# Transposed attention-times-value products with a turn back before combining, and the attention phase's slot budget

A Trainium2 kernel in Tile, reviewed for correctness before it was run.

## The reference

~~~python
import jax, jax.numpy as jnp
from jax import lax
import numpy as np
D_MODEL = 1024
BATCH = 1
SEQ = 512
DEPTH = 2
N_MIXERS = 2
N_A_LAYERS = (DEPTH + 1) // 2
N_B_LAYERS = DEPTH // 2
RMS_EPS = 1e-6
NEG_INF = -1e30
A_GROUPS = ((128, 1), (512, 4), (2048, 16))
A_N_GROUPS = len(A_GROUPS)
A_HEADS = 16
A_HEAD_DIM = D_MODEL // A_HEADS
A_WIDTH = A_HEADS * A_HEAD_DIM
A_IN_WIDTH = A_N_GROUPS * 3 * A_WIDTH
ROPE_THETA = 10000.0
B_HEADS = 4
B_KEY_DIM = D_MODEL // 2 // B_HEADS
B_VAL_DIM = D_MODEL // B_HEADS
B_QK_WIDTH = B_HEADS * B_KEY_DIM
B_V_WIDTH = B_HEADS * B_VAL_DIM
B_GATE_RANK = 16
B_GATE_TAU = 16.0
B_CHUNK = 64
B_IN_WIDTH = 2 * B_QK_WIDTH + 2 * B_V_WIDTH + 2 * B_GATE_RANK
FFN_HIDDEN = -(-8 * D_MODEL // (3 * 256)) * 256
kernel_name = "hybrid_dilated_attn_gla_encoder"
def rms_norm(x, gain):
    xf = x.astype(jnp.float32)
    y = xf * lax.rsqrt(jnp.mean(xf * xf, axis=-1, keepdims=True) + RMS_EPS)
    return (y * gain.astype(jnp.float32)).astype(x.dtype)
def rope(x, positions):
    half = x.shape[-1] // 2
    inv_freq = ROPE_THETA ** (-jnp.arange(half, dtype=jnp.float32) / half)
    ang = positions.astype(jnp.float32)[:, None] * inv_freq[None, :]
    cos = jnp.cos(ang)[:, None, :]
    sin = jnp.sin(ang)[:, None, :]
    xf = x.astype(jnp.float32)
    x1, x2 = xf[..., :half], xf[..., half:]
    return jnp.concatenate([x1 * cos - x2 * sin, x2 * cos + x1 * sin], axis=-1).astype(x.dtype)
def dilated_window_attention(q, k, v, window, dilation):
    bsz, seq, nh, dh = q.shape
    half = window // (2 * dilation)
    L = seq // dilation
    nb = -(-L // half)
    Lp = nb * half
    def to_phase(t):
        t = t.reshape(bsz, L, dilation, nh, dh)
        return jnp.moveaxis(t, 2, 1).reshape(bsz * dilation, L, nh, dh)
    n = bsz * dilation
    qp = jnp.pad(to_phase(q), ((0, 0), (0, Lp - L), (0, 0), (0, 0))).reshape(n, nb, half, nh, dh)
    def key_blocks(t):
        t = jnp.pad(to_phase(t), ((0, 0), (half, Lp - L + half), (0, 0), (0, 0)))
        t = t.reshape(n, nb + 2, half, nh, dh)
        return jnp.concatenate([t[:, :-2], t[:, 1:-1], t[:, 2:]], axis=2)
    kb = key_blocks(k)
    vb = key_blocks(v)
    tq = jnp.arange(nb)[:, None] * half + jnp.arange(half)[None, :]
    tk = jnp.arange(nb)[:, None] * half + jnp.arange(3 * half)[None, :] - half
    dist = tk[:, None, :] - tq[:, :, None]
    valid = (tk[:, None, :] >= 0) & (tk[:, None, :] < L) & (jnp.abs(dist) <= half)
    scores = jnp.einsum("nbqhd,nbkhd->nbhqk", qp.astype(jnp.float32), kb.astype(jnp.float32)) * (dh ** -0.5)
    scores = jnp.where(valid[None, :, None], scores, NEG_INF)
    m = jnp.max(scores, axis=-1, keepdims=True)
    p = jnp.exp(scores - m)
    l = jnp.sum(p, axis=-1)
    o = jnp.einsum("nbhqk,nbkhd->nbqhd", p, vb.astype(jnp.float32))
    o = o / jnp.moveaxis(l, 2, 3)[..., None]
    lse = jnp.moveaxis(m[..., 0] + jnp.log(l), 2, 3)
    def from_phase(t):
        rest = t.shape[4:]
        t = t.reshape(bsz, dilation, Lp, nh, *rest)[:, :, :L]
        return jnp.moveaxis(t, 1, 2).reshape(bsz, seq, nh, *rest)
    return from_phase(o), from_phase(lse)
def dilated_attention_mixer(h, w_in, q_gain, k_gain, w_out, positions):
    bsz, seq, _ = h.shape
    qkv = (h @ w_in).reshape(bsz, seq, A_N_GROUPS, 3, A_HEADS, A_HEAD_DIM)
    outs, lses = [], []
    for g, (window, dilation) in enumerate(A_GROUPS):
        q = rope(rms_norm(qkv[:, :, g, 0], q_gain[g]), positions)
        k = rope(rms_norm(qkv[:, :, g, 1], k_gain[g]), positions)
        v = qkv[:, :, g, 2]
        o, lse = dilated_window_attention(q, k, v, window, dilation)
        outs.append(o)
        lses.append(lse)
    alpha = jax.nn.softmax(jnp.stack(lses, axis=0), axis=0)
    out = jnp.sum(alpha[..., None] * jnp.stack(outs, axis=0), axis=0)
    return out.reshape(bsz, seq, A_WIDTH).astype(h.dtype) @ w_out
def gla_chunk(q, k, v, log_a, strict):
    bsz, nh, seq, dk = q.shape
    dv = v.shape[-1]
    nc = seq // B_CHUNK
    q = q.astype(jnp.float32).reshape(bsz, nh, nc, B_CHUNK, dk)
    k = k.astype(jnp.float32).reshape(bsz, nh, nc, B_CHUNK, dk)
    v = v.astype(jnp.float32).reshape(bsz, nh, nc, B_CHUNK, dv)
    b = jnp.cumsum(log_a.astype(jnp.float32).reshape(bsz, nh, nc, B_CHUNK, dk), axis=3)
    b_last = b[..., -1:, :]
    q_t = q * jnp.exp(b)
    k_t = k * jnp.exp(-b)
    k_end = k * jnp.exp(b_last - b)
    mask = jnp.tril(jnp.ones((B_CHUNK, B_CHUNK), dtype=bool), k=-1 if strict else 0)
    attn = jnp.where(mask, jnp.einsum("bhncd,bhnsd->bhncs", q_t, k_t), 0.0)
    o_intra = jnp.einsum("bhncs,bhnse->bhnce", attn, v)
    chunk_kv = jnp.einsum("bhncd,bhnce->bhnde", k_end, v)
    decay = jnp.exp(b_last[..., 0, :])
    def step(state, inp):
        kv_n, dec_n = inp
        return dec_n[..., None] * state + kv_n, state
    init = jnp.zeros((bsz, nh, dk, dv), jnp.float32)
    _, s_in = lax.scan(step, init, (jnp.moveaxis(chunk_kv, 2, 0), jnp.moveaxis(decay, 2, 0)))
    s_in = jnp.moveaxis(s_in, 0, 2)
    o_inter = jnp.einsum("bhncd,bhnde->bhnce", q_t, s_in)
    return (o_intra + o_inter).reshape(bsz, nh, seq, dv)
def _heads(t, nh):
    bsz, seq, _ = t.shape
    return t.reshape(bsz, seq, nh, -1).transpose(0, 2, 1, 3)
def gla_mixer(h, w_in, w_gate_f, bias_gate_f, w_gate_b, bias_gate_b, out_gain, w_out):
    bsz, seq, _ = h.shape
    proj = h @ w_in
    cuts = np.cumsum([B_QK_WIDTH, B_QK_WIDTH, B_V_WIDTH, B_V_WIDTH, B_GATE_RANK]).tolist()
    q, k, v, r, zf, zb = jnp.split(proj, cuts, axis=-1)
    q = _heads(q, B_HEADS) * (B_KEY_DIM ** -0.5)
    k = _heads(k, B_HEADS)
    v = _heads(v, B_HEADS)
    log_af = jax.nn.log_sigmoid((zf @ w_gate_f + bias_gate_f).astype(jnp.float32)) / B_GATE_TAU
    log_ab = jax.nn.log_sigmoid((zb @ w_gate_b + bias_gate_b).astype(jnp.float32)) / B_GATE_TAU
    log_af = _heads(log_af, B_HEADS)
    log_ab = _heads(log_ab, B_HEADS)
    o_f = gla_chunk(q, k, v, log_af, strict=False)
    flip = lambda t: jnp.flip(t, axis=2)
    o_b = flip(gla_chunk(flip(q), flip(k), flip(v), flip(log_ab), strict=True))
    o = (o_f + o_b).transpose(0, 2, 1, 3)
    o = rms_norm(o, out_gain).reshape(bsz, seq, B_V_WIDTH)
    o = o * jax.nn.silu(r.astype(jnp.float32))
    return o.astype(h.dtype) @ w_out
def swiglu(h, w_gate_up, w_down):
    g, u = jnp.split(h @ w_gate_up, 2, axis=-1)
    return (jax.nn.silu(g) * u) @ w_down
def setup_inputs(seed: int = 0) -> dict:
    key = jax.random.key(seed)
    ks = jax.random.split(key, 16)
    def nrm(k, shape, scale):
        return jax.random.normal(k, shape, jnp.float32) * scale
    return {
        "x": nrm(ks[0], (BATCH, SEQ, D_MODEL), 1.0),
        "attn_norm": 1.0 + nrm(ks[1], (DEPTH, D_MODEL), 0.02),
        "ffn_norm": 1.0 + nrm(ks[2], (DEPTH, D_MODEL), 0.02),
        "a_w_in": nrm(ks[3], (N_A_LAYERS, D_MODEL, A_IN_WIDTH), D_MODEL ** -0.5),
        "a_q_norm": 1.0 + nrm(ks[4], (N_A_LAYERS, A_N_GROUPS, A_HEAD_DIM), 0.02),
        "a_k_norm": 1.0 + nrm(ks[5], (N_A_LAYERS, A_N_GROUPS, A_HEAD_DIM), 0.02),
        "a_w_out": nrm(ks[6], (N_A_LAYERS, A_WIDTH, D_MODEL), A_WIDTH ** -0.5),
        "b_w_in": nrm(ks[7], (N_B_LAYERS, D_MODEL, B_IN_WIDTH), D_MODEL ** -0.5),
        "b_w_gate_f": nrm(ks[8], (N_B_LAYERS, B_GATE_RANK, B_QK_WIDTH), B_GATE_RANK ** -0.5),
        "b_gate_bias_f": nrm(ks[9], (N_B_LAYERS, B_QK_WIDTH), 0.1),
        "b_w_gate_b": nrm(ks[10], (N_B_LAYERS, B_GATE_RANK, B_QK_WIDTH), B_GATE_RANK ** -0.5),
        "b_gate_bias_b": nrm(ks[11], (N_B_LAYERS, B_QK_WIDTH), 0.1),
        "b_out_norm": 1.0 + nrm(ks[12], (N_B_LAYERS, B_HEADS, B_VAL_DIM), 0.02),
        "b_w_out": nrm(ks[13], (N_B_LAYERS, B_V_WIDTH, D_MODEL), B_V_WIDTH ** -0.5),
        "ffn_w_gate_up": nrm(ks[14], (DEPTH, D_MODEL, 2 * FFN_HIDDEN), D_MODEL ** -0.5),
        "ffn_w_down": nrm(ks[15], (DEPTH, FFN_HIDDEN, D_MODEL), FFN_HIDDEN ** -0.5),
    }
def reference(x, attn_norm, ffn_norm, a_w_in, a_q_norm, a_k_norm, a_w_out, b_w_in, b_w_gate_f, b_gate_bias_f, b_w_gate_b, b_gate_bias_b, b_out_norm, b_w_out, ffn_w_gate_up, ffn_w_down):
    positions = jnp.arange(x.shape[1])
    h = x
    for i in range(DEPTH):
        j = i // N_MIXERS
        hn = rms_norm(h, attn_norm[i])
        if i % N_MIXERS == 0:
            mix = dilated_attention_mixer(hn, a_w_in[j], a_q_norm[j], a_k_norm[j], a_w_out[j], positions)
        else:
            mix = gla_mixer(hn, b_w_in[j], b_w_gate_f[j], b_gate_bias_f[j], b_w_gate_b[j], b_gate_bias_b[j], b_out_norm[j], b_w_out[j])
        h = h + mix.astype(h.dtype)
        h = h + swiglu(rms_norm(h, ffn_norm[i]), ffn_w_gate_up[i], ffn_w_down[i]).astype(h.dtype)
    return h
_drawn_inputs = setup_inputs
def setup_inputs(seed=0):
    import zlib
    import numpy as np
    out = dict(_drawn_inputs(seed))
    spreads = {}
    factors = {'a_q_norm': 8.0,
     'a_k_norm': 8.0,
     'b_gate_bias_f': 3.728,
     'b_gate_bias_b': 3.617,
     'b_out_norm': 5.823}
    for name, (base, spread) in spreads.items():
        noise = np.random.default_rng([zlib.crc32(name.encode()), seed]).standard_normal(out[name].shape)
        drawn = base * np.exp(spread * noise) if base else spread * noise
        out[name] = __import__('jax').numpy.asarray(drawn.astype(out[name].dtype))
    for name, factor in factors.items():
        out[name] = (out[name] * factor).astype(out[name].dtype)
    return out
~~~

## The kernel before

This version passed the check below.

Parts that the change does not touch are left out, as marked.

~~~python
import math
from contextlib import ExitStack, contextmanager
from functools import partial
import numpy as np
import concourse.bacc as _bacc
import concourse.bass as bass
import concourse.tile as tile
from concourse import mybir
from concourse.bass_utils import run_bass_kernel_spmd
from concourse.masks import make_identity
F32 = mybir.dt.float32
F32R = mybir.dt.float32r
AF = mybir.ActivationFunctionType
ALU = mybir.AluOpType
AX = mybir.AxisListType
PSUM = bass.MemoryType.PSUM
DRAM = bass.MemoryType.DRAM
P = 128
D = 1024
S = 512
KT = D // P
NT = S // P
HEADS = 16
HD = 64
HID = 2816
NH = HID // P
EPS = 1e-6
BIG = 1e30
B_HEADS = 4
DV = 256
TAU = 16.0
AHEAD = 100
OUT = 300
class Trunk:
    def __init__(self, ctx, tc, ins):
        self.tc = tc
        self.nc = tc.nc
        self.ins = ins
        base = ctx.enter_context(tc.tile_pool(name="base", bufs=1))
        self.pools = {tag: (base, n) for tag, n in self.BASE.items()}
        self.ps = ctx.enter_context(tc.tile_pool(name="ps", bufs=1, space=PSUM))
        self.dr = ctx.enter_context(tc.tile_pool(name="dr", bufs=1, space=DRAM))
        self.n = 0
    BASE = {"xs": 16, "h": 8, "wf": 2, "wh": 3, "wl": 3, "R": 1, "acc": 1, "sq": 1,
            "cols": 1, "ident": 1, "ones": 1, "eps": 1}
    ATTN = {"qk": 20, "v": 8, "zs": 4, "wa": 4, "wb": 2, "sm": 3, "pt": 4, "ob": 2, "on": 2, "ao": 4,
            "tab": 2, "masks": 1, "ms": 1, "Rc": 1, "ebias": 1, "mst": 1,
            "qv": 2, "qr": 2, "qtmp": 2, "st": 2, "t2": 2, "stn": 2, "st0": 2, "mw": 2, "mL": 5}
    FFN = {"Rc": 4, "wB": 2, "a": NH - KT}
    MIX = {"wA": 4, "sh": 4, "sl": 4, "g": 7}
    GLA = {"qk": 8, "r": 8, "v": 8, "wg": 1, "z": 1, "rs": 2, "A": 2, "qs": 6, "kT": 6, "e": 4, "y": 1, "c": 1, "wa": 4,
           "state": 6, "later": 1, "reset": 1, "Rc": 1, "mid": 2, "full": 4}
    PBUFS = {"pp": 4, "s": 2, "t": 1, "o": 1}
    @contextmanager
    def phase(self, name, bufs):
        outer = self.pools
        with self.tc.tile_pool(name=name, bufs=1, reuse_waits="tile") as pool:
            self.pools = {**outer, **{tag: (pool, n) for tag, n in bufs.items()}}
            yield
        self.pools = outer
    def t(self, tag, shape=(P, S), dt=F32):
        self.n += 1
        pool, bufs = self.pools[tag]
        return pool.tile(list(shape), dt, tag=tag, name=f"{tag}_{self.n}", bufs=bufs)
    def p(self, tag, shape=(P, S)):
        self.n += 1
        return self.ps.tile(list(shape), F32, tag=tag, name=f"p{tag}_{self.n}",
                            bufs=self.PBUFS[tag])
    def consts(self):
        nc, t = self.nc, self.t
        self.cols = t("cols", (P, 48))
        nc.sync.dma_start(self.cols, self.ins["cols"])
        self.ident = t("ident", (P, P))
        make_identity(nc, self.ident)
        nc.scalar.preload_act_table_set("natural_log_exp_and_others")
        self.eps = t("eps", (P, 1))
        nc.vector.memset(self.eps, EPS)
        self.ones = t("ones", (P, P), F32R)
        nc.vector.memset(self.ones.bitcast(F32), 1.0)
    def split(self, src, shape, tag_h, tag_l):
        nc = self.nc
        hi = self.t(tag_h, shape, F32R)
        lo = self.t(tag_l, shape, F32R)
        nc.scalar.activation(hi, src, AF.Copy)
        self.low = nc.vector.tensor_sub(lo, src, hi.bitcast(F32))
        return hi, lo
    def weight(self, dram, cols):
        with self.tc.high_priority(offset=AHEAD):
            wf = self.t("wf", (P, cols))
            self.nc.sync.dma_start(wf, dram)
            return self.split(wf, (P, cols), "wh", "wl")
    def mm3(self, out, wh, wl, xh, xl, start, stop):
        mm = self.nc.tensor.matmul
        mm(out, lhsT=wh, rhs=xh, start=start, stop=False)
        mm(out, lhsT=wh, rhs=xl, start=False, stop=False)
        self.multiplied = mm(out, lhsT=wl, rhs=xh, start=False, stop=stop)
    def rsqrt_small(self, out, v, tmp):
        nc = self.nc
        nc.scalar.activation(out, v, AF.Ln)
        nc.scalar.activation(out, out, AF.Exp, scale=-0.5)
        nc.vector.tensor_mul(tmp, out, out)
        nc.vector.tensor_mul(tmp, tmp, v)
        nc.vector.tensor_scalar(tmp, tmp, -0.5, 1.5, op0=ALU.mult, op1=ALU.add)
        nc.vector.tensor_mul(out, out, tmp)
    def rsqrt_wide(self, ss, count, tag):
        nc = self.nc
        r = self.t(tag)
        nc.scalar.activation(r, ss, AF.Ln, scale=1.0 / count, bias=self.eps)
        nc.scalar.activation(r, r, AF.Exp, scale=-0.5)
        v = self.t("e")
        nc.vector.tensor_scalar(v, ss, 1.0 / count, EPS, op0=ALU.mult, op1=ALU.add)
        y2 = self.t("e")
        nc.scalar.activation(y2, r, AF.Square)
        nc.vector.scalar_tensor_tensor(v, v, -0.5, y2, op0=ALU.mult, op1=ALU.mult)
        nc.vector.scalar_tensor_tensor(r, v, 1.5, r, op0=ALU.add, op1=ALU.mult)
        return r
    def gained(self, src, col, width=S):
        nc = self.nc
        xh = self.t("xs", (P, width), F32R)
        xl = self.t("xs", (P, width), F32R)
        nc.scalar.activation(xh, src, AF.Copy, scale=col)
        nc.vector.scalar_tensor_tensor(xl, src, col, xh.bitcast(F32),
                                       op0=ALU.mult, op1=ALU.subtract)
# ... lines 124 to 137 left out
    def column_sums(self, ps, src):
        hi, lo = self.split(src, (P, S), "e", "e")
        self.nc.tensor.matmul(ps, lhsT=self.ones, rhs=hi, start=True, stop=False)
        self.nc.tensor.matmul(ps, lhsT=self.ones, rhs=lo, start=False, stop=True)
    def finish_norm(self):
        ss = self.p("s")
# ... lines 144 to 153 left out
    def enter_blocks(self, m, src, col):
# ... lines 155 to 158 left out
        else:
            xh, xl, part = self.t("xs", dt=F32R), self.t("xs", dt=F32R), src
        nc.scalar.activation(xh, part, AF.Copy, scale=col)
        nc.vector.scalar_tensor_tensor(xl, part, col, xh.bitcast(F32), op0=ALU.mult, op1=ALU.subtract)
        self.x[m] = (xh, xl)
    def block_sums(self):
# ... lines 165 to 171 left out
        def parts(m, i, n=1):
            e = f[m][:, i:i + n]
            self.on_act = nc.scalar.activation(hi[m][:, i:i + n], e, AF.Copy)
            self.on_dve = nc.vector.tensor_sub(lo[m][:, i:i + n], e, hi[m][:, i:i + n].bitcast(F32))
        for m in half:
            nc.scalar.activation(f[m][:, 2:4], self.h[m].rearrange("p (a b) -> p a b", b=256), AF.Copy, scale=c[m])
            stt(f[m][:, 0], self.h[m + 4][:, 256:S], c[m + 4], f[m][:, 3], op0=ALU.mult, op1=ALU.subtract)
            parts(m, 0)
# ... lines 180 to 190 left out
    def token_norm(self):
        nc = self.nc
        ss = self.p("t")
        for i in range(NT):
            nc.tensor.matmul(ss[:, i:i + 1], lhsT=self.acc[:, i * P:(i + 1) * P], rhs=self.ones[:, 0:1].bitcast(F32),
                             start=True, stop=True)
        v, r, tmp = (self.t("Rc", (P, 256)) for _ in range(3))
# ... lines 198 to 269 left out
    def product(self, acc, x, w, width, start):
        mm = self.nc.tensor.matmul
        per = 1024 // width
        last = KT // 2 - 1
# ... lines 274 to 283 left out
    def gate_up(self, layer, acts):
        nc = self.nc
        self.col0 = 16 + 8 * layer
        ACT, DVE = nc.scalar.activation, nc.vector
# ... lines 288 to 294 left out
        self.kept = self.dr.tile([KT, P, S], F32, name=f"h_dram_{layer}")
# ... lines 296 to 298 left out
        def turn(c):
            if done is None:
                return
            pt = self.p("to"[c % 2])
            for i in range(NT):
                nc.tensor.transpose(pt[:, i * P:(i + 1) * P], done[i // 2][:, i % 2, c * P:(c + 1) * P], self.ident)
            a = self.t("h" if len(acts) < KT else "a")
            ACT(a, pt, AF.Copy)
            acts.append(a)
        for j in range(6):
# ... lines 309 to 312 left out
            def copy(src):
                out = keep()
                for i in range(2):
                    ACT(out[:, i, 0:width], src[i][:, 0:width], AF.Copy)
                return out
            b1 = pair("pp")
# ... lines 319 to 345 left out
            if j == 0:
                R = self.token_norm()
# ... lines 348 to 384 left out
    def halves(self, a, k):
# ... lines 386 to 388 left out
        hi, lo = both[:, 0:S], both[:, S:]
        nc.scalar.activation(hi, a, AF.Copy)
        nc.vector.tensor_sub(lo, a, hi.bitcast(F32))
        return hi, lo
# ... lines 393 to 430 left out
    def attn_consts(self):
        nc, t = self.nc, self.t
        self.masks = t("masks", (P, 544))
        nc.sync.dma_start(self.masks, self.ins["masks"])
        rope = [t("on", (P, 2, 4, HD)) for _ in range(2)]
        for o in range(2):
            nc.sync.dma_start(rope[o], self.ins["rope"][o])
        gains = [t("ob", (P, 2, 3, HD)) for _ in range(2)]
        for i in range(2):
            nc.sync.dma_start(gains[i], self.ins["qk_gain"][i].partition_broadcast(P))
        self.tab = {}
        kinds = {"k": (0, (1, 1), (1, 2)), "q": (0, (0, 1), (0, 2)), "qk": (1, (0, 0), (1, 0))}
        for kind, (order, *parts) in kinds.items():
            tabs = []
            for i in range(2):
                tab = t("tab" if kind == "qk" else "qk", (P, 4, 2, HD))
                for half, (qk, g) in enumerate(parts):
                    gb = gains[i][:, qk, g, :].unsqueeze(1).to_broadcast([P, 4, HD])
                    nc.vector.scalar_tensor_tensor(
                        tab[:, :, half], gb, -0.125 if qk == 0 else 1.0, rope[order][:, i],
                        op0=ALU.mult, op1=ALU.mult)
                tabs.append(tab)
            self.tab[kind] = tabs
        ms = t("ms", (P, 12))
        half = t("mst", (P, 2, NT))
        for p in range(NT):
            for i in range(2):
                xt = t("v")
# ... lines 459 to 461 left out
        msd = self.dr.tile([S], F32, name="ms_dram")
# ... lines 463 to 482 left out
    def chunk_of(self, dram, lhs, width=S, ready=None):
        nc = self.nc
        acc = [self.p("pp") for _ in range(NT)]
        per = 1024 // width
        if ready:
            per = 1
        for kk in range(KT // per):
            wh, wl = ready[kk] if ready else self.weight(dram[kk], 1024)
            for k in range(per * kk, per * kk + per):
                f = slice((k - per * kk) * width, (k - per * kk + 1) * width)
                for i in range(NT):
                    xh, xl = lhs(k, i)
                    a = acc[i][:, 0:width]
                    mm = nc.tensor.matmul
                    mm(a, lhsT=xh, rhs=wh[:, f], start=k == 0, stop=False)
                    mm(a, lhsT=xh, rhs=wl[:, f], start=False, stop=False)
# ... lines 499 to 504 left out
    def qk_chunk(self, kind, u):
        nc = self.nc
        off, rc = (64, 4) if kind == "qk" else (0, 0)
        acc = self.chunk_of(self.ins["a_w_" + kind][u], self.tokens(off), ready=self.ready)
        self.ready = None
        if self.masks is None:
            self.attn_consts()
        zs = []
        v = self.t("qv", (P, 4, 8))
        for i in range(NT):
            z = self.t("zs")
            nc.scalar.activation(z, acc[i], AF.Copy)
            sq = self.t("wb")
            nc.scalar.activation(sq, z, AF.Square)
            nc.vector.tensor_reduce(v[:, i], sq.rearrange("p (h d) -> p h d", d=HD), AX.X, ALU.add)
            nc.vector.tensor_scalar(v[:, i], v[:, i], 1.0 / HD, self.ebias[:, rc + i:rc + i + 1],
                                    op0=ALU.mult, op1=ALU.add)
            zs.append(z)
        r = self.t("qr", (P, 4, 8))
        tmp = self.t("qtmp", (P, 4, 8))
        self.rsqrt_small(r, v, tmp)
        C, Sn = self.tab[kind]
        rot = []
        for i in range(NT):
            wa = self.t("wa")
            wb = self.t("wb")
            z4, a4, b4 = (w.rearrange("p (g h d) -> p g h d", g=2, d=HD) for w in (zs[i], wa, wb))
            bc = lambda ap, n: ap.unsqueeze(2).to_broadcast([P, 2, 4, n])
            nc.vector.tensor_mul(a4, z4, bc(C[:, i], HD))
            nc.vector.tensor_mul(b4[:, :, :, 0:32], z4[:, :, :, 32:64], bc(Sn[:, i, :, 0:32], 32))
            nc.vector.tensor_mul(b4[:, :, :, 32:64], z4[:, :, :, 0:32], bc(Sn[:, i, :, 32:64], 32))
            nc.vector.tensor_add(wa, wa, wb)
            a3 = wa.rearrange("p (h d) -> p h d", d=HD)
            nc.vector.tensor_mul(a3, a3, r[:, i].unsqueeze(2).to_broadcast([P, 8, HD]))
            rot.append(wa)
        out = []
        for c in range(4):
            ps = self.p("t" if kind == "qk" or c == 2 else "s")
            turn = lambda i: nc.tensor.transpose(ps[:, i * P:(i + 1) * P], rot[i][:, c * P:(c + 1) * P], self.ident)
            lead = turn(NT - 1)
            with self.tc.issue_after(lead.ins):
                for i in range(NT - 1):
                    turn(i)
            q = self.t("qk")
            if c % 2:
                nc.vector.tensor_copy(q, ps)
            else:
                nc.scalar.activation(q, ps, AF.Copy)
            out.append(q)
        return out[:2], out[2:]
    def v_chunk(self, dram, rc, width=S):
        acc = self.chunk_of(dram, self.tokens(0), width)
        out = []
        for i in range(NT):
            f = i * width % S
            if f == 0:
                v = self.t("v")
            out.append(v[:, f:f + width])
            self.nc.scalar.activation(out[i], acc[i][:, 0:width], AF.Copy, scale=self.Rc[:, rc + i:rc + i + 1])
        return out
    def softmax(self, ps, spans, width, mask, stats):
        nc = self.nc
        sm = self.t("sm")
        for b, (lo, hi) in enumerate(spans):
            w = slice(b * width + lo, b * width + hi)
            n, l = stats[b]
            nc.vector.tensor_tensor_reduce(sm[:, w], ps[:, w], mask[:, lo:hi], 1.0, 3e38, ALU.add, ALU.min, n)
            nc.scalar.activation(sm[:, w], sm[:, w], AF.Exp, bias=n, scale=-1.0, accum_out=l)
            if lo > 0:
                nc.gpsimd.memset(sm[:, b * width:b * width + lo], 0.0)
            if hi < width:
                nc.gpsimd.memset(sm[:, b * width + hi:(b + 1) * width], 0.0)
        return sm
    def turned(self, pss, sms, count, width, finish):
        nc = self.nc
        def turn(a, n):
            c = n * width
            return nc.tensor.transpose(pss[a][:, n * P:(n + 1) * P], sms[a][:, c:c + P], self.ident)
        last = turn(1, count - 1)
        with self.tc.issue_after(last.ins):
            for n in range(count - 1):
                turn(1, n)
            for n in range(count):
                last = turn(0, n)
        with self.tc.issue_after(last.ins):
            self.weigh_pending()
        out = [None, None]
        for a in (1, 0):
            out[a] = finish(pss[a], sms[a])
        return out
    def finish_local(self, pt, sm):
        pts = self.t("pt")
        self.nc.scalar.activation(pts, pt, AF.Copy)
        return [[pts[:, (2 * b + c) * P:(2 * b + c + 1) * P] for c in range(2)] for b in range(2)]
    def finish_dilated(self, pt, sm):
        nc = self.nc
        s3 = sm[:, 0:320].rearrange("p (b c) -> p b c", b=2)
        pts = self.t("pt", (P, 2, 2, P))
        nc.scalar.activation(pts[:, 0], pt[:, 0:2 * P].rearrange("p (b c) -> p b c", b=2), AF.Copy)
        t2 = self.t("t2", (P, 2, 32))
        for b in range(2):
            nc.vector.transpose(t2[:, b], s3[:, b, P:160])
        bd = self.masks[:, 416:544].rearrange("p (r c) -> p r c", c=32)
        nc.vector.tensor_mul(pts[:, 1].rearrange("p b (r c) -> p b r c", c=32),
                             t2.unsqueeze(2).to_broadcast([P, 2, 4, 32]),
                             bd.unsqueeze(1).to_broadcast([P, 2, 4, 32]))
        return [[pts[:, c, b] for c in range(2)] for b in range(2)]
    def weigh(self, pts, po, vals, c0, i0):
        for a in range(2):
            for b in range(2):
                o = po[:, (i0 + b) * P + a * HD:(i0 + b) * P + (a + 1) * HD]
                for c in range(2):
                    self.nc.tensor.matmul(o, lhsT=pts[a][b][c], rhs=vals(i0 + b, c, c0 + a * HD),
                                          start=c == 0, stop=c == 1)
    def weigh_pending(self):
        if self.pending:
            pts, vals, c0, i0, then = self.pending
            self.pending = None
            if i0 == 0:
                self.po = self.p("o")
            self.weigh(pts, self.po, vals, c0, i0)
            if then:
                then(self.po)
    def attend_dilated(self, u):
        nc = self.nc
        k1, k2 = self.qk_chunk("k", u)
        v = self.v_chunk(self.ins["a_w_v"][u], 0)
        q1, q2 = self.qk_chunk("q", u)
        st = self.t("st", (P, NT, 2, 4))
        o_dram = []
        def store(pr, po):
            ob = self.t("ob")
            nc.scalar.activation(ob, po, AF.Copy)
            od = self.dr.tile([S * P], F32, name=f"o_dram_{u}_{pr}")
            for r in range(4):
                nc.gpsimd.dma_start(od.rearrange("(s r c) -> r s c", r=4, c=4 * P)[r], ob[32 * r:32 * r + 32])
            o_dram.append(od)
        for pr in range(2):
            for i0 in (0, 2):
                pss = [self.p("s") for _ in range(2)]
                for b in range(2):
                    t0 = (i0 + b) * P
                    tok = slice(t0, t0 + P)
                    for a in range(2):
                        r = slice(a * HD, (a + 1) * HD)
                        nc.tensor.matmul(pss[a][:, b * 160:b * 160 + P], lhsT=q1[pr][r, tok], rhs=k1[pr][r, tok],
                                         start=True, stop=True)
                    for g in range(4):
                        sub = slice(t0 + 32 * g, t0 + 32 * g + 32)
                        for a in range(2):
                            r = slice(a * HD, (a + 1) * HD)
                            nc.tensor.matmul(pss[a][32 * g:32 * g + 32, b * 160 + P:b * 160 + 160],
                                             lhsT=q2[pr][r, sub], rhs=k2[pr][r, sub], start=True, stop=True)
                sms = []
                for a in range(2):
                    stats = [[st[:, i0 + b, s, 2 * pr + a:2 * pr + a + 1] for s in range(2)] for b in range(2)]
                    sms.append(self.softmax(pss[a], [(0, 160)] * 2, 160, self.masks[:, 0:160], stats))
                pts = self.turned(pss, sms, 2, 160, self.finish_dilated)
                vals = lambda i, c, f: v[i][:, c * 256 + f:c * 256 + f + HD]
                self.pending = pts, vals, pr * P, i0, partial(store, pr) if i0 == 2 else None
        std = self.dr.tile([S * 8], F32, name=f"st_dram_{u}")
        for r in range(4):
            nc.gpsimd.dma_start(std.rearrange("(s r c) -> r s c", r=4, c=32)[r],
                                st[32 * r:32 * r + 32].rearrange("p a b c -> p (a b c)"))
        return o_dram, std
    def attend_local(self, u, q, k, v, o_dram, std):
        nc = self.nc
        far = self.t("stn", (P, NT, 2, 4))
        nc.gpsimd.dma_start(far, std.rearrange("(j i a b) -> i j a b", i=P, a=2, b=4))
        for pr in range(2):
            on = self.t("on")
            nc.gpsimd.dma_start(on.rearrange("p (j c) -> p j c", c=P),
                                o_dram[pr].rearrange("(j i c) -> i j c", i=P, c=P))
            st = self.t("st0", (P, 2, NT, 2))
            for i0 in (0, 2):
                pss = [self.p("s") for _ in range(2)]
                spans = [(64 if i == 0 else 0, 192 if i == 3 else 256) for i in (i0, i0 + 1)]
                for b, (lo, hi) in enumerate(spans):
                    i = i0 + b
                    key0 = i * P - 64 + lo
                    for a in range(2):
                        r = slice(a * HD, (a + 1) * HD)
                        tok, keys = slice(i * P, (i + 1) * P), slice(key0, key0 + hi - lo)
                        ps = pss[a][:, b * 256 + lo:b * 256 + hi]
                        nc.tensor.matmul(ps, lhsT=q[pr][r, tok], rhs=k[pr][r, keys], start=True, stop=True)
                sms = []
                for a in range(2):
                    stats = [[st[:, s, i0 + b, a:a + 1] for s in range(2)] for b in range(2)]
                    sms.append(self.softmax(pss[a], spans, 256, self.masks[:, 160:416], stats))
                pts = self.turned(pss, sms, 4, P, self.finish_local)
                c0 = (u if u < 2 else 0) * 256 + pr * P
                vals = lambda i, c, f: v[(i + c) % 4][:, f:f + HD]
                then = partial(self.combine, u, pr, far, st, on) if i0 == 2 else None
                self.pending = pts, vals, c0, i0, then
    def combine(self, u, pr, far, st, on, po):
        nc = self.nc
        n1, l1 = (far[:, :, s, 2 * pr:2 * pr + 2] for s in range(2))
        n0, l0 = st[:, 0], st[:, 1]
        w = self.t("mw", (P, 3, NT, 2))
        nc.vector.tensor_tensor(out=w[:, 2], in0=n0, in1=n1, op=ALU.min)
        nc.vector.tensor_sub(w[:, 0], w[:, 2], n0)
        nc.vector.tensor_sub(w[:, 1], w[:, 2], n1)
        nc.scalar.activation(w[:, 0:2], w[:, 0:2], AF.Exp)
        L = self.t("mL", (P, 2, NT, 2))
# ... lines 709 to 713 left out
        nc.vector.tensor_mul(w[:, 1], w[:, 1], L[:, 0])
        ob = self.t("ob")
        v4 = lambda ap: ap.rearrange("p (j a d) -> p j a d", a=2, d=HD)
        wb = lambda s: w[:, s].unsqueeze(3).to_broadcast([P, NT, 2, HD])
        nc.vector.tensor_mul(v4(ob), v4(po), wb(0))
        nc.vector.tensor_mul(v4(on), v4(on), wb(1))
        nc.vector.tensor_add(ob, ob, on)
        pt = self.p("t")
        for i in range(NT):
            nc.tensor.transpose(pt[:, i * P:(i + 1) * P], ob[:, i * P:(i + 1) * P], self.ident)
        if u >= 2:
            tag = ("ao", "qk")[u - 2]
            self.o.append(self.split(pt, (P, S), tag, tag))
        elif self.inputs_read:
            self.o.append(self.split(pt, (P, S), "xs", "xs"))
        else:
            ao = self.t("ao")
            nc.scalar.activation(ao, pt, AF.Copy)
            self.o.append(ao)
    def load_x(self, name, pad):
        self.x = []
        for m in range(KT):
            xf = self.t("on" if pad else "qk", (P, S + pad))
            self.nc.sync.dma_start(xf[:, pad:pad + S], self.ins[name][m])
            if pad:
                self.nc.sync.dma_start(xf[:, 0:64], self.ins[name][m][:, S - 64:S])
            self.x.append(self.gained(xf, self.cols[:, m:m + 1], S + pad))
    def first_tiles(self):
# ... lines 742 to 744 left out
        for m in range(KT):
            xf = self.t("qk")
            self.nc.sync.dma_start(xf, self.ins["xT_ph"][m])
            wf = self.t("qk")
            self.nc.sync.dma_start(wf, dram[m // 2][:, (m % 2) * S:(m % 2 + 1) * S])
            self.x.append(self.gained(xf, self.cols[:, m:m + 1]))
            ready.append(self.split(wf, (P, S), "wh", "wl"))
        return ready
    def attention(self):
        self.masks = None
        self.pending = None
        with self.phase("attn", self.ATTN):
            self.ready = self.first_tiles()
            far = [self.attend_dilated(u) for u in range(4)]
            self.load_x("xT", 64)
            qk = [self.qk_chunk("qk", 0)]
            v = [self.v_chunk(self.ins["a_w_v0"], 8)] * 2
            self.o = []
            self.inputs_read = False
            for u in range(4):
                if u < 3:
                    qk.append(self.qk_chunk("qk", u + 1))
                if u == 2:
                    v += [self.v_chunk(self.ins["a_w_v0b"][i], 8, 256) for i in range(2)]
                    self.o = [self.split(e, (P, S), "xs", "xs") for e in self.o]
                    self.inputs_read = True
                self.attend_local(u, *qk[u], v[u], *far[u])
            self.weigh_pending()
            o = self.o
# ... lines 774 to 794 left out
    def gla_body(self):
        nc = self.nc
        ACT, DVE = nc.scalar.activation, nc.vector
        lin = self.linear
        R = self.finish_norm()
# ... lines 800 to 802 left out
        wz3 = wz.rearrange("p (k c) -> p k c", c=32)
        ACT(wzs[:, :, 0:32], wz3, AF.Copy)
        DVE.tensor_sub(wzs[:, :, 32:64], wz3, wzs[:, :, 0:32].bitcast(F32))
        pz = self.p("pp")
        for k in range(KT):
            xh, xl = self.x[k]
            if k > 0:
                nc.tensor.matmul(pz[0:32], lhsT=wzs[:, k, 0:32], rhs=xl, start=False, stop=False)
            nc.tensor.matmul(pz[0:64], lhsT=wzs[:, k], rhs=xh, start=k == 0, stop=k == KT - 1)
            if k == 0:
                nc.tensor.matmul(pz[0:32], lhsT=wzs[:, k, 0:32], rhs=xl, start=False, stop=False)
        wgf = self.t("wf", (96, 1024))
        for i in range(3):
            nc.sync.dma_start(wgf[32 * i:32 * i + 32], self.ins["b_w_gate"])
        wg = self.t("wg", (96, 1024), F32R)
        ACT(wg, wgf, AF.Copy)
        DVE.tensor_sub(wg[64:96], wgf[64:96], wg[64:96].bitcast(F32))
        zl = self.t("y")
# ... lines 821 to 825 left out
        for r in (0, 64):
            ACT(z[r:r + 32], zf[0:32], AF.Copy)
        DVE.tensor_sub(z[32:64], zf[0:32], z[0:32].bitcast(F32))
        reset = self.t("reset")
# ... lines 830 to 835 left out
        pr = self.p("t")
        for i in range(NT):
            nc.tensor.transpose(pr[:, i * P:(i + 1) * P], R[:, i * P:(i + 1) * P], self.ident)
        Rc = self.t("Rc", (P, 12))
        DVE.tensor_copy(Rc[:, 0:4], pr[:, 0:S:P])
        q, k = [None] * 4, [None] * 4
        v = []
        o = [None] * 8
        def qk(h):
            for dst, base, sc in ((q, 0, 128 ** -0.5), (k, 4, 1.0)):
                ps = lin(self.ins["b_w_qk"][base + h])
                if base == 0:
                    self.projected = self.multiplied
                dst[h] = self.t("qk")
                DVE.scalar_tensor_tensor(dst[h], ps, sc, R, op0=ALU.mult, op1=ALU.mult)
        def vals(half):
            acc = self.chunk_of(self.ins["b_w_v"][half], lambda kk, i: [x[:, i * P:(i + 1) * P] for x in self.x[kk]])
            for i in range(NT):
                vt = self.t("v")
                ACT(vt, acc[i], AF.Copy, scale=Rc[:, i:i + 1])
                v.append(vt)
        def gate(h, d):
            ps = self.p("t")
            col = slice(d * S + h * P, d * S + (h + 1) * P)
            nc.tensor.matmul(ps, lhsT=wg[:, col], rhs=z, start=True, stop=True)
            bias = self.cols[:, 32 + 4 * d + h:33 + 4 * d + h]
            e = self.t("e")
# ... lines 863 to 872 left out
        def weights(h, d):
# ... lines 874 to 883 left out
            DVE.tensor_sub(c4[:, :, near], c4[:, :, near], m.unsqueeze(2).to_broadcast([P, 4, 64]))
            qt, kt = self.t("qs"), self.t("wa")
            ACT(kt, c, AF.Exp, scale=1.0 / TAU)
            ACT(qt, c, AF.Exp, scale=-1.0 / TAU)
            DVE.tensor_mul(kt, kt, k[h])
            DVE.tensor_mul(qt, qt, q[h])
            kE = self.t("wa")
            DVE.tensor_mul(v4(kE)[:, here], v4(kt)[:, here], f[:, here].unsqueeze(2).to_broadcast([P, 3, P]))
            return qt, kt, kE, f, here
        def decay(qt, kt, kE, f, here):
            pa = self.p("s")
            for i in range(NT):
                tok = slice(i * P, (i + 1) * P)
                nc.tensor.matmul(pa[:, tok], lhsT=kt[:, tok], rhs=qt[:, tok], start=True, stop=True)
            span = slice(here.start * P, here.stop * P)
            pt = self.p("t")
            for i in range(here.start, here.stop):
                nc.tensor.transpose(pt[:, i * P:(i + 1) * P], kE[:, i * P:(i + 1) * P], self.ident)
            kT = self.t("kT")
            ACT(kT[:, span], pt[:, span], AF.Copy)
            return pa, qt, kT, f
        def scores(fwd, bwd):
            pf, *fwd = decay(*fwd)
            A = self.t("A")
            ACT(A, pf, AF.Copy)
            pb, *bwd = decay(*bwd)
            blocks = lambda ap: ap.rearrange("p (n c) -> p n c", c=P)
            DVE.copy_predicated(blocks(A), later.unsqueeze(1).to_broadcast([P, NT, P]),
                                blocks(pb))
            return A, fwd, bwd
        def states(h, d, kT, full):
            out = [None] * NT
            prev = None
            steps = list(range(NT - 1) if d == 0 else range(NT - 1, 0, -1))
            two, one = self.p("s"), self.p("t")
            sums = [two[:, 0:DV], two[:, DV:S], one[:, 0:DV]]
            for i, pk in zip(steps, sums):
                nc.tensor.matmul(pk, lhsT=kT[:, i * P:(i + 1) * P],
                                 rhs=v[4 * (h // 2) + i][:, (h % 2) * DV:(h % 2 + 1) * DV], start=True, stop=True)
            for i, pk in zip(steps, sums):
                nxt = self.t("state", (P, DV))
                if prev is None:
                    ACT(nxt, pk, AF.Copy)
                else:
                    DVE.scalar_tensor_tensor(nxt, prev, full[:, i:i + 1], pk, op0=ALU.mult, op1=ALU.add)
# ... lines 929 to 931 left out
        def core(h, A, fwd, bwd):
            inter = [(states(h, d, kT, full), qs) for d, (qs, kT, full) in enumerate((fwd, bwd))]
            sq = []
            for e in range(2):
                po = self.p("o")
                col = (h % 2) * DV + e * P
                for i in range(NT):
                    tok = slice(i * P, (i + 1) * P)
                    terms = [(v[4 * (h // 2) + i][:, col:col + P], A)]
                    terms += [(st[i][:, e * P:(e + 1) * P], qs) for st, qs in inter if st[i] is not None]
                    for n, (lt, r) in enumerate(terms):
                        nc.tensor.matmul(po[:, tok], lhsT=lt, rhs=r[:, tok], start=n == 0, stop=n == len(terms) - 1)
                ot = self.t("qk")
                ACT(ot, po, AF.Copy)
                o[2 * h + e] = ot
                s = self.t("e")
                ACT(s, po, AF.Square)
                sq.append(s)
            DVE.tensor_add(sq[0], sq[0], sq[1])
            ps = self.p("t")
            nc.tensor.matmul(ps, lhsT=self.ones.bitcast(F32), rhs=sq[0], start=True, stop=True)
            rs = self.rsqrt_wide(ps, DV, "rs")
            for e in range(2):
                o[2 * h + e] = (o[2 * h + e], rs)
        for half in range(2):
            h = 2 * half
            qk(h)
            first = [weights(h, d) for d in range(2)]
            qk(h + 1)
            with self.tc.issue_after(self.projected.ins):
                first = scores(*first)
            second = [weights(h + 1, d) for d in range(2)]
            vals(half)
            with self.tc.issue_after(self.projected.ins):
                second = scores(*second)
# ... lines 967 to 982 left out
def host(x, attn_norm, ffn_norm, a_w_in, a_q_norm, a_k_norm, a_w_out, b_w_in, b_w_gate_f, b_gate_bias_f,
# ... lines 984 to 990 left out
    xT = x[0].T
    a["x_tok"] = np.ascontiguousarray(x[0].reshape(32, 4, NT, D).transpose(1, 0, 2, 3).reshape(P, NT, D))
    a["xT"] = np.ascontiguousarray(xT.reshape(KT, P, S))
    a["xT_ph"] = np.ascontiguousarray(xT.reshape(KT, P, 32, 4, NT).transpose(0, 1, 4, 3, 2).reshape(KT, P, S))
    a["cols"] = np.ascontiguousarray(np.concatenate(
        [col(attn_norm[0]), col(attn_norm[1]), col(ffn_norm[0]), col(ffn_norm[1]),
# ... lines 997 to 1008 left out
    g = np.stack([a_q_norm[0], a_k_norm[0]])
    a["qk_gain"] = np.ascontiguousarray(np.stack([g, np.roll(g, 32, axis=-1)]).reshape(2, 2 * 3 * HD))
    w = blocks(a_w_out[0])
    a["a_w_out"] = np.ascontiguousarray(w[:, :, 0:6 * P])
# ... lines 1013 to 1028 left out
    a["later"] = (np.arange(P)[:, None] > np.arange(P)[None, :]).astype(np.float32)
    half = HD // 2
    inv = (np.float32(10000.0) ** (-np.arange(half, dtype=np.float32) / np.float32(half))).astype(np.float32)
    ang = np.arange(S, dtype=np.float32)[:, None] * inv[None, :]
    cos, sin = np.cos(ang.astype(np.float64)), np.sin(ang.astype(np.float64))
    cs = np.stack([np.concatenate([cos, cos], 1), np.concatenate([-sin, sin], 1)]).astype(np.float32)
    ph = cs.reshape(2, 32, 4, NT, HD).transpose(2, 1, 0, 3, 4).reshape(P, 2, NT, HD)
    nat = cs.reshape(2, NT, P, HD).transpose(2, 0, 1, 3)
    a["rope"] = np.ascontiguousarray(np.stack([ph, nat]))
    i = np.arange(P)
# ... lines 1039 to 1046 left out
def build(arrays, phases=("attn", "ffn0", "gla", "ffn1")):
    nc = _bacc.Bacc("TRN2", target_bir_lowering=False, num_devices=1)
    ins = {n: nc.dram_tensor(f"in_{n}_dram", v.shape, F32, kind="ExternalInput").ap() for n, v in arrays.items()}
    out = nc.dram_tensor("out_0_dram", (KT, P, S), F32, kind="ExternalOutput").ap()
# ... lines 1051 to 1075 left out
~~~

## The change

The product of probabilities and values is turned round. The values become the 64-column stationary operand and the probabilities stream 128 queries wide, so the two heads of a pair fill the two halves of the PSUM partitions. A new helper, `back`, copies the finished block to SBUF and transposes it, so that `store` and `combine` still receive tokens on partitions. The SBUF for the extra tile comes from the `ao` tag, which gives one buffer to the new `oT` tag.

~~~diff
--- before.py
+++ after.py
@@ -42,9 +42,9 @@
         self.dr = ctx.enter_context(tc.tile_pool(name="dr", bufs=1, space=DRAM))
         self.n = 0
     BASE = {"xs": 16, "h": 8, "wf": 2, "wh": 3, "wl": 3, "R": 1, "acc": 1, "sq": 1,
             "cols": 1, "ident": 1, "ones": 1, "eps": 1}
-    ATTN = {"qk": 20, "v": 8, "zs": 4, "wa": 4, "wb": 2, "sm": 3, "pt": 4, "ob": 2, "on": 2, "ao": 4,
+    ATTN = {"qk": 20, "v": 8, "zs": 4, "wa": 4, "wb": 2, "sm": 3, "pt": 4, "ob": 2, "on": 2, "ao": 3, "oT": 1,
             "tab": 2, "masks": 1, "ms": 1, "Rc": 1, "ebias": 1, "mst": 1,
             "qv": 2, "qr": 2, "qtmp": 2, "st": 2, "t2": 2, "stn": 2, "st0": 2, "mw": 2, "mL": 5}
     FFN = {"Rc": 4, "wB": 2, "a": NH - KT}
     MIX = {"wA": 4, "sh": 4, "sl": 4, "g": 7}
@@ -609,13 +609,13 @@
                              t2.unsqueeze(2).to_broadcast([P, 2, 4, 32]),
                              bd.unsqueeze(1).to_broadcast([P, 2, 4, 32]))
         return [[pts[:, c, b] for c in range(2)] for b in range(2)]
     def weigh(self, pts, po, vals, c0, i0):
-        for a in range(2):
-            for b in range(2):
-                o = po[:, (i0 + b) * P + a * HD:(i0 + b) * P + (a + 1) * HD]
-                for c in range(2):
-                    self.nc.tensor.matmul(o, lhsT=pts[a][b][c], rhs=vals(i0 + b, c, c0 + a * HD),
+        for b in range(2):
+            for c in range(2):
+                for a in range(2):
+                    o = po[a * HD:(a + 1) * HD, (i0 + b) * P:(i0 + b + 1) * P]
+                    self.nc.tensor.matmul(o, lhsT=vals(i0 + b, c, c0 + a * HD), rhs=pts[a][b][c],
                                           start=c == 0, stop=c == 1)
     def weigh_pending(self):
         if self.pending:
             pts, vals, c0, i0, then = self.pending
@@ -623,9 +623,16 @@
             if i0 == 0:
                 self.po = self.p("o")
             self.weigh(pts, self.po, vals, c0, i0)
             if then:
-                then(self.po)
+                then(self.back(self.po))
+    def back(self, po):
+        oT = self.t("oT")
+        self.nc.scalar.activation(oT, po, AF.Copy)
+        pt = self.p("t")
+        for i in range(NT):
+            self.nc.tensor.transpose(pt[:, i * P:(i + 1) * P], oT[:, i * P:(i + 1) * P], self.ident)
+        return pt
     def attend_dilated(self, u):
         nc = self.nc
         k1, k2 = self.qk_chunk("k", u)
         v = self.v_chunk(self.ins["a_w_v"][u], 0)
~~~

## The check

The check is the build for the chip, then a run in the instruction-level simulator with its race detector on. The run must end, and the outputs must be finite and agree with the reference within bounds. The ways it can end:

A. it passes
B. a data race: two accesses to the same memory (SBUF, PSUM or DRAM) that nothing orders, a PSUM bank conflict among them
C. a semaphore race: a wait that different increments can meet, or an increment or clear that is not ordered with a wait and can change what the wait sees
D. deadlock or hang: instructions wait on each other for ever, whether the build finds the cycle, the simulator stops, or the run times out
E. NaN or inf turns up in an output or on the way
F. wrong values: finite, but they differ from the reference by more than the check allows
G. a read of memory that was never written or still holds another tile's data, or an access out of bounds
H. the build refuses the kernel: no space, an operand or instruction that the hardware rules do not allow, or a check of the builder such as low-precision accumulation
I. the chip stops the program with an error

## The review, before the run

**Layout of `weigh`: safe.** `lhsT=vals(...)` is [128 keys, 64] and `rhs=pts[a][b][c]` is [128 keys, 128 queries]. The result is [64, 128], which matches `po[a * HD:(a + 1) * HD, (i0 + b) * P:(i0 + b + 1) * P]`. Two values of `i0` and two of `b` fill all four column blocks, and `a` fills both partition halves.

**Accumulation: safe.** The loop now opens both heads' groups before closing either. Head 0 writes partitions 0-63 and head 1 writes 64-127. The Trainium skill's PSUM page says a starting matmul clears bits only in the bank and the 32-partition quadrants it writes. The groups use quadrants 0-1 and 2-3, so neither clears the other. The next `b` starts after the previous `b` has both its terms.

**Column position: likely legal.** The output starts at partition 64 with 64 columns. The dilated scores already place plain fp32 outputs at `32 * g`.

**`back`: safe in values.** Transposing `oT[:, i * P:(i + 1) * P]` gives tokens by `a * 64 + d`, which is the old layout of `po`. `store` and `v4(po)` therefore read the same indices as before.

**PSUM slots: safe alone.** Tag `t` has one bank. In `combine`, the turned block is last read by `tensor_mul(v4(ob), v4(po), wb(0))`. The second `self.p("t")` is written by transposes that need `ob`, hence later. The `o` bank is freed by the copy to `oT`. `issue_after` only places these PE instructions after the score transposes, which do not need them.

**SBUF size: unchanged.** `ao` loses one [128, 512] fp32 tile and `oT` gains one.

**The `ao` count: least trusted.** `weigh_pending` runs each `combine` at the next `turned`, one half-step late.
- Before `u == 2`, the combines of (0,0), (0,1) and (1,0) have run. Each takes one plain `ao = self.t("ao")`, so three are live. Three slots suffice here.
- At `u == 2`, `self.split(e, (P, S), "xs", "xs")` moves those three to `xs` and frees the slots. `inputs_read` becomes true, so (1,1) goes straight to `xs`.
- For head group 2, `tag = ("ao", "qk")[u - 2]` selects `ao`, and `self.split(pt, (P, S), tag, tag)` takes two tiles, `hi` and `lo`. This happens for `pr` 0 and for `pr` 1, so four tiles are needed.

All four go into `self.o`, which is read only after the loop, by the output projection. With three slots, (2,0) holds `hi` and `lo`, and (2,1) holds `hi`. The `lo` of (2,1) needs a fourth slot.

A slot is freed only after the projection's last read of one of those tiles. Each of the eight output blocks sums over all the `self.o` entries, including the missing `lo`. The projection body is not shown. To free a slot early it would have to finish every output block's use of entry 4 before any block waited for entry 5.

That looks unlikely, and the one `t` bank is held up as well. The stalled `tensor_sub(lo, src, ...)` still has to read the `pt` of `combine`, so `t` stays occupied. The later `back` calls, including both for group 3, need `t`. Group 3 cannot finish, and neither can the projection. The old value of 4 was exactly this peak.

The scheduler meets the cycle while assigning slots, so it should be reported at build, before any simulated instruction. The cycle has no data race in it, and Tile generates the semaphores.

**Numerics: safe.** Products stay fp32 with the same two-term sums. The extra copy and transpose are fp32.

Chances: A 4%, B 1%, C 0.5%, D 89%, E 0.5%, F 2%, G 1%, H 1.5%, I 0.5%.

Forecast: D

## The result

The version deadlocked.

~~~text
DeadlockException: Deadlock detected!
Tile wh_1105_5787 (needed by I-5789, InstActivation from kernel.py::84) is waiting for a slot of tag 'wh' of pool 'base' (bufs=3); all of that tag's slots are held by wh_1093_5709, wh_1097_5735, wh_1101_5761.
Tile wf_1112_5837 (needed by I-5838, InstDMACopy from kernel.py::90) is waiting for a slot of tag 'wf' of pool 'base' (bufs=2); all of that tag's slots are held by wf_1104_5785, wf_1108_5811.
Tile ao_1043_5493 (needed by I-5495, InstTensorTensor from kernel.py::85) is waiting for a slot of tag 'ao' of pool 'attn' (bufs=3); all of that tag's slots are held by ao_1018_5378, ao_1019_5379, ao_1042_5492.
Tile pt_1060_5578 (needed by I-5579, InstMatmult from kernel.py::633) is waiting for a slot of tag 't' of pool 'ps' (bufs=1); all of that tag's slots are held by pt_1041_5487.
Tile oT_1076_5659 (needed by I-5660, InstActivation from kernel.py::630) is waiting for a slot of tag 'oT' of pool 'attn' (bufs=1); all of that tag's slots are held by oT_1059_5576.
If the tiles on a line above must be live at the same time, raise bufs= for their tag or give some of them another tag.
  line 1078, in kernel: nc = build(arrays)
  line 1058, in build: with tile.TileContext(nc) as tc, ExitStack() as ctx:
~~~

## The repair

A later version passed the same check. Against the failing version:

~~~diff
--- before.py
+++ after.py
@@ -37,19 +37,19 @@
         self.nc = tc.nc
         self.ins = ins
         base = ctx.enter_context(tc.tile_pool(name="base", bufs=1))
         self.pools = {tag: (base, n) for tag, n in self.BASE.items()}
         self.ps = ctx.enter_context(tc.tile_pool(name="ps", bufs=1, space=PSUM))
         self.dr = ctx.enter_context(tc.tile_pool(name="dr", bufs=1, space=DRAM))
         self.n = 0
     BASE = {"xs": 16, "h": 8, "wf": 2, "wh": 3, "wl": 3, "R": 1, "acc": 1, "sq": 1,
             "cols": 1, "ident": 1, "ones": 1, "eps": 1}
-    ATTN = {"qk": 20, "v": 8, "zs": 4, "wa": 4, "wb": 2, "sm": 3, "pt": 4, "ob": 2, "on": 2, "ao": 3, "oT": 1,
+    ATTN = {"qk": 20, "v": 8, "zs": 4, "wa": 4, "wb": 2, "sm": 3, "pt": 4, "ob": 2, "on": 2, "ao": 4,
             "tab": 2, "masks": 1, "ms": 1, "Rc": 1, "ebias": 1, "mst": 1,
             "qv": 2, "qr": 2, "qtmp": 2, "st": 2, "t2": 2, "stn": 2, "st0": 2, "mw": 2, "mL": 5}
     FFN = {"Rc": 4, "wB": 2, "a": NH - KT}
     MIX = {"wA": 4, "sh": 4, "sl": 4, "g": 7}
     GLA = {"qk": 8, "r": 8, "v": 8, "wg": 1, "z": 1, "rs": 2, "A": 2, "qs": 6, "kT": 6, "e": 4, "y": 1, "c": 1, "wa": 4,
            "state": 6, "later": 1, "reset": 1, "Rc": 1, "mid": 2, "full": 4}
     PBUFS = {"pp": 4, "s": 2, "t": 1, "o": 1}
     @contextmanager
     def phase(self, name, bufs):
@@ -620,19 +620,19 @@
         if self.pending:
             pts, vals, c0, i0, then = self.pending
             self.pending = None
             if i0 == 0:
                 self.po = self.p("o")
             self.weigh(pts, self.po, vals, c0, i0)
             if then:
                 then(self.back(self.po))
     def back(self, po):
-        oT = self.t("oT")
+        oT = self.t("ob")
         self.nc.scalar.activation(oT, po, AF.Copy)
         pt = self.p("t")
         for i in range(NT):
             self.nc.tensor.transpose(pt[:, i * P:(i + 1) * P], oT[:, i * P:(i + 1) * P], self.ident)
         return pt
     def attend_dilated(self, u):
         nc = self.nc
         k1, k2 = self.qk_chunk("k", u)
         v = self.v_chunk(self.ins["a_w_v"][u], 0)
~~~

## Which parts matter

Each of these was run through the same check:

- only the part of the repair at lines 629 to 629 (from `oT = self.t("oT")`) of the failing version: deadlocked, as before

## Why

**The fault is the slot count of `ao`.** The change cuts `"ao": 4` to `"ao": 3` in `ATTN` and gives the freed tile to `"oT": 1`. The code still needs four `ao` slots at once.

**The count.** `weigh_pending` runs each `combine` at the next `turned`, or after the loop for the last one.
- The combines of (u, pr) = (0,0), (0,1) and (1,0) each take one plain `ao`. The line `self.o = [self.split(e, (P, S), "xs", "xs") for e in self.o]` at `u == 2` moves those three to `xs`.
- The combine of (1,1) runs after `self.inputs_read = True`, so it uses `xs`.
- For group 2, `tag = ("ao", "qk")[u - 2]` gives `ao`, and `self.split(pt, (P, S), tag, tag)` takes `hi` and `lo`. Over `pr` 0 and 1 that makes four tiles.
- All four stay in `self.o`, which is used after the loop.

**The message, in code order.** The numbers count allocations, so they show the order.
- `ao_1018` and `ao_1019` are `hi` and `lo` of (2,0), and `ao_1042` is `hi` of (2,1). They hold the three slots.
- `ao_1043` is `lo` of (2,1), first written by the `tensor_sub` at line 85. It is the waiter. It comes after the holders' allocations but before the code that reads them for the last time, behind the loop. No slot can come free before that later code has run.
- That `tensor_sub` also reads `pt_1041`, the block turned in the same `combine`, so the only `t` bank stays held.
- `pt_1060`, written by the transpose at line 633 in the `back` of (3,0), comes later and waits for that bank. `oT_1059` therefore waits for its reader, and `oT_1076`, in the `back` of (3,1) after the loop, waits for `oT_1059`.
- `wf_1112` and `wh_1105` come later still. They are further weight tiles, queued behind earlier ones whose readers have not all run.

The last of the later reads are held up behind work that needs the stuck operands; with the projection's body left out, this link is inferred from the message. The stuck `lo` needs a slot that only those reads release. That is the cycle.

**The repair.** Going back to `"ao": 4` gives `lo` of (2,1) its slot at once. The `tensor_sub` can then run, `pt_1041` is released and the rest of the chain can follow. This removes the cause and does not merely silence the check.

The line `oT = self.t("ob")` does not cure the deadlock: that part alone was run and deadlocked as before. Its role is to drop the `oT` tag, so the repaired `ATTN` line equals the one that passed before the change. The two `ob` slots serve `back` and `store` or `combine` in turn, because `oT` is last read by the transposes, before `combine` or `store` uses their result. The full repair passed with this sharing.

**Not settled.** `"ao": 4` beside `"oT": 1` was not run, so it is unknown whether one more [128, 512] fp32 tile (2 KiB per partition) would have fitted. The body of the output projection is left out, so the exact read that each weight tile waits for cannot be named. The turned `weigh` loop and the transposes in `back` are unchanged in the version that passed, so they are not the cause.

## On a chip

Nothing reaches a chip, because the build raises `DeadlockException` on leaving `tile.TileContext` and yields no program. This rests on the tool message; no run on a chip is shown.

## The review in hindsight

The review was right, and the deciding step was the count: "For head group 2, `tag = ("ao", "qk")[u - 2]` selects `ao`", two tiles for each `pr`, so four against three slots. The message shows that state exactly: two tiles from one combine and one from the next as holders, with the `tensor_sub` of the next tile waiting.

The second link also held. The review said the stalled subtraction keeps the only `t` bank and that both `back` calls of group 3 stop behind it. The message lists `pt_1041` as the holder, `pt_1060` as the waiter and `oT_1076` behind `oT_1059`.

One step could not be checked against printed kernel code: "Each of the eight output blocks sums over all the `self.o` entries" follows from `@ w_out` in the reference, but the order in which the projection reads the entries is left out. The review admitted that the body was missing and added the argument over the `t` bank.

## What to carry to other kernels

When a change takes a slot from one tag to pay for another, count the peak of live tiles of the poorer tag over every trip, including tiles that go into a list and are read only after the loop. A helper that allocates two tiles of one tag, as `split` does here, counts twice. Then look at what the stalled instruction still has to read: here a single-buffer PSUM tile carried one missing SBUF slot on to both later `back` calls. Paying with a tag whose tiles are already short-lived, as `ob` is here, kept the long-lived tag whole in the version that passed.
